# A change to a kernel

A Trainium2 kernel in raw Bass. Each change is traced through the code before it is run; then its result is given, and at the end why.

## The inputs

From the reference program:

~~~python
D_MODEL = 1024
BATCH = 1
SEQ = 256
DEPTH = 1
CHUNK = 64
Q_BLOCK = 128
RMS_EPS = 1e-6
ROPE_THETA = 10000.0
MAX_STREAM_OFFSET_CHUNKS = 512
DA_HEADS = 8
DA_HEAD_DIM = 64
DA_QK_WIDTH = DA_HEADS * 2 * DA_HEAD_DIM
DA_V_DIM = 2 * DA_HEAD_DIM
DA_V_WIDTH = DA_HEADS * DA_V_DIM
MLA_HEADS = 8
MLA_Q_RANK = 384
MLA_KV_RANK = 256
MLA_NOPE_DIM = 128
MLA_ROPE_DIM = 64
MLA_V_DIM = 128
MLA_QK_DIM = MLA_NOPE_DIM + MLA_ROPE_DIM
MLA_V_WIDTH = MLA_HEADS * MLA_V_DIM
IN_SPLITS = (DA_QK_WIDTH, DA_QK_WIDTH, DA_V_WIDTH, MLA_Q_RANK, MLA_KV_RANK, MLA_ROPE_DIM,
             D_MODEL, D_MODEL)
IN_COLS = sum(IN_SPLITS)
D_FF = ((8 * D_MODEL // 3 + 255) // 256) * 256
RET_HEADS = 8
RET_QK_DIM = 64
RET_V_DIM = 128
DSA_HEADS = 8
DSA_HEAD_DIM = 64
DSA_KV_LATENT = 128
IDX_HEADS = 8
IDX_DIM = 64
IDX_TOPK = 256
N_BUCKETS = 32
MAX_DISTANCE = 128
N_GROUPS = 4
EXPERTS_PER_GROUP = 4
N_EXPERTS = N_GROUPS * EXPERTS_PER_GROUP
EXPERT_FF = 256
EXPERT_TOPK = 2
MOE_BLOCK = 4096
def setup_inputs(seed=0):
    out = dict(first_inputs(seed))
    for name, value in second_inputs(seed + 1).items():
        if name != "x":
            out[name + "_2"] = value
    return out
def setup_inputs(seed=0):
    import zlib
    import numpy as np
    out = dict(_drawn_inputs(seed))
    spreads = {}
    factors = {'q_a_norm': 6.802,
     'kv_a_norm': 4.676,
     'b_ada_2': 8.0,
     'norm_mix_g_2': 5.597,
     'ret_gn_g_2': 8.0,
     'dsa_kv_norm_g_2': 8.0,
     'rel_bias_2': 6.849,
     'b_gate_2': 8.0,
     'norm_ffn_g_2': 5.275,
     'b_group_router_2': 8.0,
     'b_expert_router_2': 8.0}
    for name, (base, spread) in spreads.items():
        noise = np.random.default_rng([zlib.crc32(name.encode()), seed]).standard_normal(out[name].shape)
        drawn = base * np.exp(spread * noise) if base else spread * noise
        out[name] = __import__('jax').numpy.asarray(drawn.astype(out[name].dtype))
    for name, factor in factors.items():
        out[name] = (out[name] * factor).astype(out[name].dtype)
    return out
~~~

## The kernel

This version passes the check below. Parts that the changes do not touch are left out, as marked.

~~~python
from contextlib import ExitStack
import numpy as np
import concourse.bass as bass
from concourse import mybir
F32 = mybir.dt.float32
F32R = mybir.dt.float32r
I32 = mybir.dt.int32
ALU = mybir.AluOpType
ACT = mybir.ActivationFunctionType
AX = mybir.AxisListType
P = 128
D = 1024
S = 256
NT = S // P
# ... lines 15 to 33 left out
EW = 256
# ... lines 35 to 48 left out
JOBS = [("x1", D, EPS, 2, 2), ("cq", QR, EPS, 2, 2), ("ckv", KVR, EPS, 2, 2)]
# ... lines 50 to 70 left out
def shape_constants():
# ... lines 72 to 81 left out
    half = np.arange(32, dtype=np.float32)
# ... lines 83 to 94 left out
    x[:, X_COEF:X_COEF + 30] = np.array([row for _, row in CHOICES], np.float32).ravel()
    x[:, X_BASE:X_BASE + 10] = [base for base, _ in CHOICES]
# ... lines 97 to 131 left out
def plan_turns():
    order = [(f"x1.{g}", "dve") for g in range(4)]
# ... lines 134 to 184 left out
TURNS, TURN_NAMES = plan_turns()
# ... lines 186 to 246 left out
def two_blocks(nc, ins, consts, one_hot_d, small_d, lambda_d, router_d, rel_rows, out):
    ctx = ExitStack()
    with ctx:
# ... lines 250 to 297 left out
        sco = psum("sco", [P, 2, W])
        ident = cst[:, C_ID:C_ID + P]
# ... lines 300 to 305 left out
        xn, _ = carve(0, NT, D)
# ... lines 307 to 367 left out
        def columns_bank(number, g):
            return lin[:, 2 * (number % 2) + g, 0:S] if g < 2 else sco[:, g - 2, 0:S]
        act_s, _ = carve(4096, NT, EW)
        hid, _ = carve(4608, NT, EW)
        y_bank = [[lin[:, 2, :], lin[:, 3, :]], [sco[:, 0, :], sco[:, 1, :]]]
# ... lines 373 to 379 left out
        ss_at = sum(n for _, n in cols.values())
# ... lines 381 to 416 left out
        x_in = [sem(f"x_rows{t}_landed") for t in range(NT)]
# ... lines 418 to 546 left out
        def _(sp):
# ... lines 548 to 550 left out
            def load(name, col=None, shift=0, first=None, looped=False, parts=None):
# ... lines 552 to 554 left out
                for part in range(-(-nk // UK)):
# ... lines 556 to 560 left out
                    where = slice(c0, c0 + width) if col is None else bass.ds(col, width)
# ... lines 562 to 647 left out
            sp.dma_start(x[:, 0, :], ins["x"][0, 0:P, :]).then_inc(x_in[0], 16)
# ... lines 649 to 651 left out
            sp.dma_start(x[:, 1, :], ins["x"][0, P:S, :]).then_inc(x_in[1], 16)
# ... lines 653 to 667 left out
            for name in BLOCK_NAMES[BLOCK_NAMES.index("in6"):BLOCK_NAMES.index("pb1") + 1]:
                _, u0, units, _, _ = BLOCKS[name]
# ... lines 670 to 719 left out
        def _(pool):
# ... lines 721 to 764 left out
            norm_jobs("x1", "x1")
            pool.tensor_scalar(st("half_r"), stat[:, jobs["x1"][1] + 2:jobs["x1"][1] + 4], 0.5, None, ALU.mult)\
# ... lines 767 to 860 left out
        def _(act):
# ... lines 862 to 888 left out
            def split_to(n):
                while split_at[0] < min(n, N_UNITS):
                    split(split_at[0])
                    split_at[0] += 1
# ... lines 893 to 903 left out
            def split_ahead(n):
                ended = []
                for _ in range(n):
# ... lines 907 to 910 left out
            def evacuate(name):
                number, u0, units, _, _ = BLOCKS[name]
# ... lines 913 to 928 left out
                for t in range(NT):
# ... lines 930 to 933 left out
                    elif kind == "in" and n < 6:
                        i = act.activation(qkv[:, t, n * W:(n + 1) * W], lin[:, bank + t, :], ACT.Copy,
                                           scale=rstd("x1", t))
                    elif kind == "in":
                        c, w = (n - 6) * W, IN1[n][1]
                        i = act.activation(lat[:, t, c:c + w], lin[:, bank + t, 0:w], ACT.Copy, scale=rstd("x1", t))
# ... lines 940 to 952 left out
            def block_loop(first, pairs, target, scale=lambda t: 1.0, start=None):
                number, u0, units, _, _ = BLOCKS[first]
# ... lines 955 to 971 left out
                with act.Fori(1, pairs) as i:
                    pair(i, True)
                split_at[0] = u0 + LEAD + 8 * pairs
                unit_at[0] += 8 * pairs
            def bank_of(name):
                return turn[:, TURNS[name][0] % 2, :]
            def turned_hi(name, hi, k0, nk):
                act.wait_ge(turned, TURNS[name][0] + 1)
                src = bank_of(name)[:, 0:nk * S].rearrange("p (k n) -> p k n", k=nk)
                act.activation(hi[:, k0:k0 + nk, :], src, ACT.Copy).then_inc(turn_hi, 1)
            def rows_hi_bank(label, g, scale=1.0):
                act.wait_ge(turned, TURNS[f"{label}.{g}"][0] + 1)
                act.activation(a_hi[:, 4 * (g % 2):4 * (g % 2) + 4, g // 2 * P:(g // 2 + 1) * P],
                               bank_of(f"{label}.{g}").rearrange("p (k n) -> p k n", k=4), ACT.Copy, scale=scale)\
                    .then_inc(turn_hi, 1)
            def rows_hi(label, t, scale=1.0):
                for g in (2 * t, 2 * t + 1):
                    rows_hi_bank(label, g, scale)
            def turned_copy(name, targets):
                act.wait_ge(turned, TURNS[name][0] + 1)
                for dst, src, scale in targets:
                    i = act.activation(dst, src, ACT.Copy, scale=scale)
                i.then_inc(freed["act"], 1)
            def squares(name, sources):
                for a, src in enumerate(sources):
                    if sq_at[0]:
                        act.wait_ge(sq_act, sq_at[0])
                    sq_at[0] += 1
                    junk = act_junk[:, 0:int(np.prod(src.shape[1:]))]
                    if len(src.shape) == 3:
                        junk = junk.rearrange("p (a n) -> p a n", a=src.shape[1])
                    act.activation(junk, src, ACT.Square, accum_out=ss(name, a)).then_inc(sq_act, 1)
            def exps(n, comps):
                act.wait_ge(masked, n + 1)
                if n >= 2:
                    act.wait_ge(mixed, n - 1)
                for j in range(comps):
                    for t in range(NT):
                        c = slice(0, P) if t == 0 else slice(P, SC_W)
                        k = 4 * (n % 2) + 2 * t + j
                        dst = probs[:, n % 2, j, c]
                        if comps == 2:
                            src = sco[:, j, c]
                        elif n < 2 * HEADS:
                            src = sco[:, n % 2, c]
                        else:
                            src = dst
                        i = act.activation(dst, src, ACT.Exp, bias=st("nmax", k, 1), accum_out=st("rsum", k, 1))
                i.then_inc(expd, 1)
            def probs_out(name, i, before):
                if i >= 2:
                    act.wait_ge(turned, TURNS[f"{before}{i - 2}"][0] + 1)
                turned_copy(name, [(probs_t[:, i % 2, :], bank_of(name)[:, 0:SC_W], 1.0)])
            def gained_hi(g):
                act.wait_ge(turned, TURNS[f"x1.{g}"][0] + 1)
                for k in range(4):
                    kt = 4 * (g % 2) + k
                    i = act.activation(a_hi[:, kt, g // 2 * P:(g // 2 + 1) * P], bank_of(f"x1.{g}")[:, k * P:(k + 1) * P],
                                       ACT.Copy, scale=gain_col[:, kt:kt + 1])
                i.then_inc(turn_hi, 1)
            act.wait_ge(pool_step, 1)
# ... lines 1033 to 1046 stand in the diff
                    act.activation(c_col[:, :], probs[:, 0, 0, 0:DK], ACT.Silu).then_inc(silu_c, 1)
                    act.activation(router_hi[:, :, :], router[:, :, :], ACT.Copy).then_inc(route_hi, 1)
                if k == 2:
                    act.wait_ge(angles, 1)
                    act.activation(trig[:, 0:2, :, :].rearrange("p a t n -> p (a t n)"), mix[:, 0:P], ACT.Sin)\
                        .then_inc(sines, 1)
                if k == 4:
                    act.wait_ge(lam_in, 1)
                    act.activation(st("lam", 2, 2), st("lam", 0, 2), ACT.Exp).then_inc(lam_exp, 1)
                if k == 3:
                    act.wait_ge(rstd_ready, 1)
                    act.wait_ge(half_ready, 1)
            block_loop("in0", 2, qkv, lambda t: rstd("x1", t), start_step)
            fill(0, "in7")
            act.wait_ge(evac["act"], BLOCKS["in7"][4])
            squares("cq", [lat[:, t, 0:QR] for t in range(NT)])
            squares("ckv", [lat[:, t, QR:QR + KVR] for t in range(NT)])
            fill(0, "in4")
            fill(2)
            turned_copy("bv", [(probs_t[0:HEADS, 1, :], bank_of("bv")[0:HEADS, 0:SC_W], 1.0)])
            turned_hi("cl.0", b_hi, 0, 2)
            turned_hi("cl.1", b_hi, 2, 2)
            fill(1)
            turned_hi("cl.2", b_hi, 4, 1)
            def ada_out(n0, n1):
                for n in range(n0, n1):
                    turned_copy(f"ad{n}", [(mod[:, n * W:(n + 1) * W], bank_of(f"ad{n}"), 1.0)])
            def shift_copied(n0, n1):
                for n in range(n0, n1):
                    act.wait_ge(shift_summed, n + 1)
                    act.activation(mod[:, n * W:(n + 1) * W], sco[:, n % 2, :], ACT.Copy).then_inc(shift_out, 1)
            def q_and_k_out(name, h, scale):
                b = bank_of(name)
                turned_copy(name, [(qk_t[:, h, 0:S], b[:, 0:S], scale), (qk_t[:, h, S:2 * S], b[:, S:2 * S], 1.0)])
            q_and_k_out("qk0", 0, DA_HD ** -0.5)
            q_and_k_out("qk1", 1, DA_HD ** -0.5)
            fill(0, "in5")
            for i in range(HEADS + 2):
                if i + 2 < HEADS:
                    q_and_k_out(f"qk{i + 2}", i + 2, DA_HD ** -0.5)
                ended = split_ahead(DA_FILL[i][0])
                if i == HEADS + 1:
                    turned_hi("oa.1", a_hi, 2, 2)
                ended += split_ahead(DA_FILL[i][1])
                if i < HEADS:
                    exps(i, 2)
                if i == 2:
                    act.wait_ge(bv_in, 16)
                if 1 <= i <= HEADS:
                    probs_out(f"dap{i - 1}", i - 1, "dao")
                for name in ended:
                    evacuate(name)
                if i >= 2:
                    act.wait_ge(turned, TURNS[f"dao{i - 2}"][0] + 1)
                    squares(f"da{i - 2}", [bank_of(f"dao{i - 2}")[:, P * t:P * t + P] for t in range(NT)])
                if i == HEADS:
                    turned_hi("oa.0", a_hi, 0, 2)
                for name in split_ahead(DA_FILL[i][2]):
                    evacuate(name)
            scale = MLA_QK ** -0.5
            turned_hi("oa.2", a_hi, 4, 2)
            for g in range(2):
                act.wait_ge(rope_turned, g + 1)
                act.activation(va[0][:, g * W:(g + 1) * W], sco[:, g, :], ACT.Copy, scale=scale)\
# ... lines 1111 to 1175 left out
            def mlp(name, label, n, scale=lambda t: 1.0):
                u = BLOCKS[name][1]
                turn0 = TURNS[f"{label}0"][0]
# ... lines 1179 to 1220 left out
            squares("ffn.1", [sco[:, 0:2, :]])
# ... lines 1222 to 1261 left out
            for i in range(HEADS):
# ... lines 1263 to 1265 left out
                act.activation(probs[:, i % 2, 0, :], sco[:, i % 2, 0:SC_W], ACT.Relu).then_inc(relud, 1)
# ... lines 1267 to 1396 left out
            act.activation(mix[0:20, 0:S], sco[0:20, 0, 0:S], ACT.Copy).then_inc(routed_out, 1)
# ... lines 1398 to 1465 left out
        def _(dve):
# ... lines 1467 to 1489 left out
            def split_to(n):
                while split_at[0] < min(n, N_UNITS):
                    split(split_at[0])
                    split_at[0] += 1
# ... lines 1494 to 1501 left out
            def evacuate(name):
                number, u0, units, _, _ = BLOCKS[name]
# ... lines 1504 to 1539 left out
            def merge_last(name, gate, label, next_block, count):
# ... lines 1541 to 1545 left out
                rows_lo(label, 0, 0.5)
# ... lines 1547 to 1549 left out
                rows_lo(label, 1, 0.5)
# ... lines 1551 to 1595 left out
            def rows_lo_bank(label, g, scale=None):
# ... lines 1597 to 1599 left out
                src = bank_of(f"{label}.{g}").rearrange("p (k n) -> p k n", k=4)
                if scale is None:
                    i = dve.tensor_tensor(a_lo[part], src, a_hi[part].bitcast(F32), ALU.subtract)
                else:
                    i = dve.scalar_tensor_tensor(out=a_lo[part], in0=src, scalar=scale, in1=a_hi[part].bitcast(F32),
                                                 op0=ALU.mult, op1=ALU.subtract)
                i.then_inc(freed["dve"], 1)
            def rows_lo(label, t, scale=None):
                for g in (2 * t, 2 * t + 1):
                    rows_lo_bank(label, g, scale)
            def wait_norm(name):
                dve.wait_ge(rstd_ready, jobs[name][0] + 1)
            def rotate1(v, t, groups, out=None):
                rotate(dve, step, tmp, v, trig[:, 0, t, :], trig[:, 1, t, :], trig[:, 2, t, :], groups, out)
            def row_maxima(n, comps):
                dve.wait_ge(scored, n + 1)
                b = slice(0, 2) if comps == 2 else slice(n % 2, n % 2 + 1)
                late = sco[0:CHUNK, b, :].rearrange("p j (b c) -> p j b c", c=S)[:, :, :, CHUNK:P]
                step(dve.memset(late, NEG))
                maxima(n, comps, sco[:, b, 0:SC_W])
            def maxima(n, comps, s):
                k = 4 * (n % 2)
                for t in range(NT):
                    c = slice(0, P) if t == 0 else slice(P, SC_W)
                    i = dve.tensor_reduce(st("nmax", k + 2 * t, comps), s[:, :, c], AX.X, ALU.max, negate=True)
                i.then_inc(masked, 1)
            def rows_normalised(n):
                dve.wait_ge(expd, n + 1)
                k = 4 * (n % 2)
                step(dve.reciprocal(st("rinv", k, 4)[:, 0:4:2], st("rsum", k, 4)[:, 0:4:2]))
                for t, c in ((0, slice(0, P)), (1, slice(P, SC_W))):
                    p = probs[:, n % 2, 0, c]
                    i = dve.tensor_scalar(p, p, st("rinv", k + 2 * t, 1), None, ALU.mult)
                i.then_inc(mixed, 1)
            def gained(t, gain):
                return dve.tensor_tensor(xn[:, t, :], x[:, t, :], gain, ALU.mult)
            def modulated(name, t, shift):
                wait_norm(f"{name}.{t}")
                dve.scalar_tensor_tensor(out=xn[:, t, :], in0=xn[:, t, :], scalar=rstd(name, t), in1=shift,
                                         op0=ALU.mult, op1=ALU.add).then_inc(xn_ready, 1)
            def weighted(t, banks, gain, name=None):
                for n in range(2):
                    if name is not None:
                        dve.wait_ge(sq_act, jobs[f"{name}.{t}"][5] + min(0, n + 1 - jobs[f"{name}.{t}"][4]))
                    step.mark(dve.tensor_tensor(xn[:, t, n * W:(n + 1) * W], banks[n], gain[:, n * W:(n + 1) * W],
                                                ALU.mult))
            def add_normed(name, t):
                wait_norm(f"{name}.{t}")
                step.wait()
                dve.scalar_tensor_tensor(out=x[:, t, :], in0=xn[:, t, :], scalar=rstd(name, t), in1=x[:, t, :],
                                         op0=ALU.mult, op1=ALU.add).then_inc(x_ready, 1)
            def gained_lo(g):
                turn_pairs[0] += 1
                dve.wait_ge(turn_hi, turn_pairs[0])
                for k in range(4):
                    kt = 4 * (g % 2) + k
                    part = (slice(None), kt, slice(g // 2 * P, (g // 2 + 1) * P))
                    i = dve.scalar_tensor_tensor(out=a_lo[part], in0=bank_of(f"x1.{g}")[:, k * P:(k + 1) * P],
                                                 scalar=gain_col[:, kt:kt + 1], in1=a_hi[part].bitcast(F32),
                                                 op0=ALU.mult, op1=ALU.subtract)
                i.then_inc(freed["dve"], 1)
            dve.wait_ge(gain_turned, 1)
            dve.tensor_copy(gain_col[:, :], sco[:, 0, 0:DK]).then_inc(gain_ready, 1)
# ... lines 1663 to 1673 stand in the diff
            kmul = tmp[:, 0, 0:P]
            for t in range(NT):
                for a in range(2):
                    step.mark(dve.tensor_scalar(mix[:, 64 * a + 32 * t:64 * a + 32 * t + 32],
                                                cst[:, C_FREQ:C_FREQ + 32], st("pos", t, 1), None, ALU.mult))
            step.wait()
            step.mark(dve.tensor_scalar(kmul[:, 0:64], half, 1.0 / (2 * np.pi), 0.25, ALU.mult, ALU.add))
            step.mark(dve.tensor_scalar(kmul[:, 64:128], two, 1.0 / (2 * np.pi), None, ALU.mult))
            step.wait()
            step(dve.tensor_scalar(kmul, kmul, ROUND, None, ALU.add))
            step(dve.tensor_scalar(kmul, kmul, ROUND, None, ALU.subtract))
            for part in TWO_PI_PARTS:
                step(dve.scalar_tensor_tensor(out=whole, in0=kmul, scalar=-part, in1=whole, op0=ALU.mult,
                                              op1=ALU.add))
            step(dve.tensor_scalar(half, half, float(np.float32(np.pi / 2)), None, ALU.add))
            dve.tensor_scalar(whole, whole, 3.1415925, -3.1415925, ALU.min, ALU.max).then_inc(angles, 1)
            def start_step(k):
                if k == 3:
                    dve.wait_ge(consts_in, 96)
                    for a in range(2):
                        lq, lk = (probs[:, 1, 0, 128 * a + 64 * b:128 * a + 64 * b + 64] for b in range(2))
                        step(dve.tensor_tensor(tmp[:, 1, 0:64], lq, lk, ALU.mult))
                        i = dve.tensor_reduce(st("lam", a, 1), tmp[:, 1, 0:64], AX.X, ALU.add)
                        if a == 0:
                            step(i)
                        else:
                            i.then_inc(lam_in, 1)
                elif k == 5:
                    dve.wait_ge(route_hi, 1)
                    dve.tensor_tensor(router_lo[:, :, :], router[:, :, :], router_hi[:, :, :].bitcast(F32),
                                      ALU.subtract).then_inc(route_lo, 1)
                elif k == 4:
                    dve.wait_ge(sines, 1)
                    step(dve.tensor_scalar(trig[:, 2, :, :], trig[:, 1, :, :], -1.0, None, ALU.mult))
                    cst_sin2 = cst[:, C_SIN2:C_SIN2 + 64].rearrange("p (t n) -> p t n", t=NT)
                    step(dve.tensor_scalar(trig[:, 3, :, :], cst_sin2, -1.0, None, ALU.mult))
                    dve.nop().then_inc(tables_ready, 1)
                elif k == 6:
                    dve.wait_ge(lam_exp, 1)
                    step(dve.tensor_tensor(st("lam", 4, 1), st("lam", 3, 1), st("lam", 2, 1), ALU.subtract))
                    step(dve.tensor_scalar(st("lam", 5, 1), st("lam", 4, 1), -LAMBDA_INIT, None, ALU.add))
                    step(dve.tensor_scalar(small[:, SM_DA:SM_DA + P], small[:, SM_DA:SM_DA + P], 1.0 - LAMBDA_INIT,
                                           None, ALU.mult))
                elif k == 7:
                    dve.wait_ge(silu_c, 1)
                    dve.wait_ge(bias_in, 16)
            block_loop("in0", 2, None, start_step)
            fill(0, "in4")
            for name, at, n, gain in (("cq", 0, QR, SM_CQ), ("ckv", QR, KVR, SM_CKV)):
                wait_norm(name)
                for t in range(NT):
                    i = dve.scalar_tensor_tensor(out=lat[:, t, at:at + n], in0=lat[:, t, at:at + n],
                                                 scalar=rstd(name, t), in1=small[:, gain:gain + n], op0=ALU.mult,
                                                 op1=ALU.mult)
                    i.then_inc(lat_ready, 1)
            fill(2)
            turned_lo("cl.0", b_hi, b_lo, 0, 2)
            turned_lo("cl.1", b_hi, b_lo, 2, 2)
            fill(1)
            turned_lo("cl.2", b_hi, b_lo, 4, 1)
            fill(0, "in5")
# ... lines 1735 to 1975 left out
            for i in range(HEADS + 3):
                if i < HEADS:
                    dve.wait_ge(ret_scored, i + 1)
                    dve.wait_ge(decay, i + 1)
                    dve.scalar_tensor_tensor(out=probs_t[:, i % 2, :], in0=sco[:, i % 2, 0:SC_W],
# ... lines 1981 to 2004 left out
            def biased(i):
# ... lines 2006 to 2010 left out
                dve.scalar_tensor_tensor(out=probs[:, h, 0, :], in0=sco[:, h, 0:SC_W], scalar=64 ** -0.5,
# ... lines 2012 to 2136 left out
            b = sco[:, 1, 0:40].rearrange("p (t n) -> p t n", t=NT)
# ... lines 2138 to 2159 left out
            step(dve.tensor_scalar(large, sco[:, 1, 64:68], P + 0.5, None, ALU.is_gt))
# ... lines 2161 to 2169 left out
            dve.tensor_copy(member[:, 8:16], sco[:, 0, 0:8]).then_inc(dve_step, 1)
# ... lines 2171 to 2243 left out
            def by_choice_of(first, terms):
                n = terms[0][2]
                out = gate_out[:, :, first:first + n]
                for a, (at, scalar, _) in enumerate(terms):
# ... lines 2248 to 2317 left out
        def _(pe):
# ... lines 2319 to 2337 left out
            def column_unit(name, part):
                number, u0, units, _, _ = BLOCKS[name]
# ... lines 2340 to 2346 left out
                        i = three(columns_bank(number, g), wh[:, k, c], wl[:, k, c], a_hi[:, kt, :], a_lo[:, kt, :],
                                  kt == 0, kt == DK - 1)
                i.then_inc(used, 1)
            def product_unit(name, part, shift=0, first=None, tokens=(0, 1)):
                if name in ("jn6", "jn7"):
                    return column_unit(name, part)
                if name in pair_of:
                    pairs_freed(f"{pair_of[name]}.{part}")
                if name == "pb0":
                    pairs_freed(f"mo{2 * part + 1}")
                number, u0, units, _, _ = BLOCKS[name]
                if first is not None:
                    number, u0 = first
                nk_all, width = LOADS[name][3], LOADS[name][2]
                u = u0 + part
                pe.wait_ge(lo_ready, u + 1 + shift)
                hi, lo, k0 = left(name)
                wh = w_hi[:, u % NSLOT, :].rearrange("p (k n) -> p k n", k=UK)
                wl = w_lo[:, u % NSLOT, :].rearrange("p (k n) -> p k n", k=UK)
                for k in range(min(UK, nk_all - part * UK)):
                    kt = part * UK + k
                    start, stop = kt == 0, kt == nk_all - 1
                    for t in tokens:
                        c = slice(t * P, (t + 1) * P)
                        i = three(lin[:, 2 * (number % 2) + t, 0:width], hi[:, k0 + kt, c], lo[:, k0 + kt, c],
                                  wh[:, k, 0:width], wl[:, k, 0:width], start, stop)
                if 1 in tokens:
                    i.then_inc(used, 1)
                return i
            def unit_operands(name, part):
                number, u0, units, _, _ = BLOCKS[name]
                hi, lo, k0 = left(name)
                wh, wl = (v[:, (u0 + part) % NSLOT, :].rearrange("p (k n) -> p k n", k=UK) for v in (w_hi, w_lo))
                return 2 * (number % 2), hi[:, k0:, :], lo[:, k0:, :], wh, wl, u0 + part, units * UK
            def unit_high(name, part, t):
                bank, hi, lo, wh, wl, u, nk_all = unit_operands(name, part)
                pe.wait_ge(hi_ready, u + 1)
                for k in range(UK):
                    kt = part * UK + k
                    pe.matmul(lin[:, bank + t, :], hi[:, kt, t * P:(t + 1) * P], wh[:, k, :], start=kt == 0, stop=False)
            def unit_rest(name, part, t):
                bank, hi, lo, wh, wl, u, nk_all = unit_operands(name, part)
                pe.wait_ge(lo_ready, u + 1)
                c = slice(t * P, (t + 1) * P)
                for k in range(UK):
                    kt = part * UK + k
                    pe.matmul(lin[:, bank + t, :], hi[:, kt, c], wl[:, k, :], start=False, stop=False)
                    i = pe.matmul(lin[:, bank + t, :], lo[:, kt, c], wh[:, k, :], start=False, stop=kt == nk_all - 1)
                if t == 1:
                    i.then_inc(used, 1)
                return i
            def turned_block(name, label, *rows_from, first_done=None):
                if name != "xo0":
                    bank_free(name)
                def high(part, t):
                    if part % 2 == 0:
                        pe.wait_ge(turn_hi, HI_MADE[f"{label}.{2 * t + part // 2}"])
                    unit_high(name, part, t)
                def rest(part, t):
                    if part % 2 == 0:
# ... lines 2407 to 2417 stand in the diff
                    rest(0, 0)
                    rest(1, 0)
                    high(3, 0)
                    rest(2, 0)
                    turn_second(label, *rows_from)
                i = rest(3, 0)
                if first_done is not None:
                    i.then_inc(first_done, 1)
                high(0, 1)
                high(1, 1)
                for part in range(4):
                    rest(part, 1)
                    if part < 2:
                        high(part + 2, 1)
                unit_at[0] += 4
            def block_by_rows(name, beside=None):
                bank_free(name)
                units = BLOCKS[name][2]
                for part in range(units):
                    i = product_unit(name, part, tokens=(0,))
                i.then_inc(first_rows, 1)
                for part in range(units):
                    product_unit(name, part, tokens=(1,))
                    if beside is not None and part == units - 2:
                        beside()
                unit_at[0] += units
            def fill(n, until=None):
                end = unit_at[0] + n if until is None else BLOCKS[until][1] + BLOCKS[until][2]
                while unit_at[0] < end:
                    for name in BLOCK_NAMES:
                        _, u0, units, _, _ = BLOCKS[name]
                        if u0 <= unit_at[0] < u0 + units:
                            if unit_at[0] == u0:
                                bank_free(name)
                            product_unit(name, unit_at[0] - u0)
                    unit_at[0] += 1
            def block_loop(first, pairs, label, *rows_from):
                number, u0, units, engine, count = BLOCKS[first]
                for before in BLOCK_NAMES[max(0, number - 2):number]:
                    pe.wait_ge(evac[BLOCKS[before][3]], BLOCKS[before][4])
                turned_block(first, label, *rows_from)
                for part in range(4):
                    product_unit(first, part, 0, (number + 1, u0 + 4))
                with pe.Fori(1, pairs) as i:
                    for j in range(2):
                        pe.wait_ge(evac[engine], i * 2 + (count - 2 + j))
                        for part in range(4):
                            product_unit(first, part, i * 8, (number + j, u0 + 4 * j))
                unit_at[0] += 8 * pairs - 4
            def turn_bank(name):
                number = TURNS[name][0]
                assert number == turn_at[0], (name, number, turn_at[0])
                turn_at[0] += 1
                if number >= 2:
                    _, engine, count = TURNS[TURN_NAMES[number - 2]]
                    pe.wait_ge(freed[engine], count)
                return turn[:, number % 2, :]
            def turn_all(name, sources):
                b = turn_bank(name)
                at = 0
                for src in sources:
                    n, m = src.shape[-1], src.shape[0]
                    i = pe.transpose(b[0:n, at:at + m], src, ident[0:m, 0:m])
                    at += m
                i.then_inc(turned, 1)
            def turn_rows(label, source, n_k=DK):
                for g in range(-(-n_k // 2)):
                    turn_all(f"{label}.{g}", [source(t, k) for k in range(2 * g, min(n_k, 2 * g + 2))
                                              for t in range(NT)])
            def turn_block(label, t, source, ready, count):
                if label == "x1":
                    pe.wait_ge(x_in[t], 16)
                else:
                    pe.wait_ge(ready, count + t)
                for g in (2 * t, 2 * t + 1):
                    turn_all(f"{label}.{g}", [col(source[:, t, :], k) for k in range(4 * (g % 2), 4 * (g % 2) + 4)])
            def turn_first(label, count, source=xn, ready=xn_ready):
                turn_block(label, 0, source, ready, count)
            def turn_second(label, count, source=xn, ready=xn_ready):
                turn_block(label, 1, source, ready, count)
            def pairs_freed(name):
                _, engine, count = TURNS[name]
                pe.wait_ge(freed[engine], count)
            def col(v, k, n=P):
                return v[:, k * n:(k + 1) * n]
            def scores(bank, q, k):
                pe.matmul(bank[:, 0:P], q[:, 0:P], k[:, 0:P], start=True, stop=True)
                return pe.matmul(bank[:, P:SC_W], q[:, P:S], k[:, 0:S], start=True, stop=True)
            def turn_probs(name, p):
                turn_all(name, [p[:, 0:P], p[:, P:2 * P], p[:, 2 * P:3 * P]])
            def weigh(name, p, v, width):
                b = turn_bank(name)
                pe.matmul(b[:, 0:width], p[:, 0:P], v[0], start=True, stop=True)
                pe.matmul(b[:, width:2 * width], p[:, P:2 * P], v[0], start=True, stop=False)
                pe.matmul(b[:, width:2 * width], p[:, 2 * P:3 * P], v[1], start=False, stop=True).then_inc(turned, 1)
            def weigh_columns(name, p, v):
                b = turn_bank(name)
                pe.matmul(b[:, 0:S], v[0], p[:, 0:S], start=True, stop=False)
                pe.matmul(b[:, P:S], v[1], p[:, S:S + P], start=False, stop=True).then_inc(turned, 1)
            def shift_sums(n0, n1):
                pe.wait_ge(ada_done, 2 * DK)
                for n in range(n0, n1):
                    if n >= 2:
                        pe.wait_ge(shift_out, n - 1)
                    pe.matmul(sco[:, n % 2, :], ones[:, :].broadcast_to([P, P]), mod[:, n * W:(n + 1) * W],
                              start=True, stop=True).then_inc(shift_summed, 1)
            def ada_sums(n0, n1):
                pe.wait_ge(ada_done, DK * ((n1 + 1) // 2))
# ... lines 2526 to 2537 stand in the diff
            pe.wait_ge(one_hot_in, 16)
            pe.wait_ge(consts_in, 96)
            b = turn_bank("bv")
            pe.matmul(b[0:HEADS, 0:SC_W], rel_bias[:, :], probs_t[0:BUCKETS, 0, :], start=True, stop=True)\
              .then_inc(turned, 1)
            pe.wait_ge(lat_ready, 2 * NT)
            for g in range(2):
                turn_all(f"cl.{g}", [col(lat[:, t, :], k) for k in (2 * g, 2 * g + 1) for t in range(NT)])
            fill(1)
            turn_all("cl.2", [col(lat[:, t, :], 4) for t in range(NT)])
            def turn_qk(h):
                turn_all(f"qk{h}", [qkv[:, t, c + h * P:c + (h + 1) * P] for c in (0, D) for t in range(NT)])
            def turn_heads(g):
                turn_all(f"oa.{g}", [head_out[:, t, k, :] for k in (2 * g, 2 * g + 1) for t in range(NT)])
            pe.wait_ge(roped_qk, 1)
            turn_qk(0)
            turn_qk(1)
            fill(0, "in5")
            for i in range(HEADS + 2):
                if i + 2 < HEADS:
                    turn_qk(i + 2)
                if i == 0:
                    pairs_freed("cl.2")
                fill(DA_FILL[i][0])
                if i == HEADS + 1:
                    turn_heads(1)
                if i < HEADS:
                    pe.wait_ge(freed["act"], TURNS[f"qk{i}"][2])
                    if i >= 1:
                        pe.wait_ge(expd, i)
                    for c, keys in ((slice(0, P), slice(S, S + P)), (slice(P, SC_W), slice(S, 2 * S))):
                        qt = slice(0, P) if c.start == 0 else slice(P, S)
                        for j in range(2):
                            rows_j = slice(DA_HD * j, DA_HD * (j + 1))
                            m = pe.matmul(sco[:, j, c], qk_t[rows_j, i, qt], qk_t[rows_j, i, keys], start=True, stop=True)
                    m.then_inc(scored, 1)
                fill(DA_FILL[i][1])
                if 1 <= i <= HEADS:
                    pe.wait_ge(mixed, i)
                    turn_probs(f"dap{i - 1}", mix)
                if i >= 2:
                    h = i - 2
                    pe.wait_ge(freed["act"], TURNS[f"dap{h}"][2])
                    if h == 0:
                        pe.wait_ge(evac["act"], BLOCKS["in5"][4])
                    weigh(f"dao{h}", probs_t[:, h % 2, :], [va[t][:, h * P:(h + 1) * P] for t in range(NT)], P)
                if i == HEADS:
                    turn_heads(0)
                fill(DA_FILL[i][2])
            qh = [qb[:, t, :].rearrange("p (h n) -> p h n", h=HEADS) for t in range(NT)]
            turn_heads(2)
            pe.wait_ge(roped, 1)
            pe.wait_ge(expd, HEADS)
            for g in range(2):
                for n in range(4):
                    i = pe.transpose(sco[:, g, n * P:(n + 1) * P], col(q_roped[n % 2], 2 * g + n // 2), ident)
                i.then_inc(rope_turned, 1)
            fill(1)
            pe.wait_ge(freed["dve"], TURNS["dao7"][2])
            turn_heads(3)
            b = turn_bank("kr")
            for t in range(NT):
                i = pe.transpose(b[:, t * P:(t + 1) * P], k_roped[t], ident)
            i.then_inc(turned, 1)
            pe.wait_ge(halves_clear, 2)
            def turn_mq(h):
                turn_all(f"mq{h}", [qh[t][:, h, 0:NOPE] for t in range(NT)]
# ... lines 2605 to 2609 left out
            for i in range(HEADS + 2):
                if i + 2 < HEADS:
                    turn_mq(i + 2)
                if i < HEADS:
# ... lines 2614 to 2619 left out
                    b = sco[:, n % 2, :]
# ... lines 2621 to 2638 left out
            def turn_x2(g):
                pe.wait_ge((x2_half, xn_ready)[g % 2], g // 2 + 1)
                turn_all(f"x2.{g}", [col(xn[:, g // 2, :], k) for k in range(4 * (g % 2), 4 * (g % 2) + 4)])
# ... lines 2642 to 2645 left out
            def mlp(name, label, n, rows_label):
                u = BLOCKS[name][1]
                turn0, _, freed0 = TURNS[f"{label}0"]
# ... lines 2649 to 2687 left out
                def last_down(e, u):
                    pe.wait_ge(turn_hi, HI_MADE[f"{label}{e}"])
# ... lines 2690 to 2712 left out
                def turn_hidden(e, shift_e=0):
                    pe.wait_ge(hid_ready, e + 1 + shift_e)
                    for k in range(2):
                        for t in range(NT):
                            at = k * S + t * P
                            i = pe.transpose(turn[:, 0, at:at + P], hid[:, t, k * P:(k + 1) * P], ident)
# ... lines 2719 to 2779 left out
            def turn_r(g):
                turn_all(f"rt{g}", [col(zz[:, t, c:c + W], g) for c in (RQ, RK) for t in range(NT)])
# ... lines 2782 to 2787 left out
            turn_all("lt", [zz[:, t, DKV:DKV + P] for t in range(NT)])
# ... lines 2789 to 2798 left out
            turn_all("dt4", [probs_t[:, t, 0:P] for t in range(NT)] + [zz[:, t, DKV:DKV + P] for t in range(NT)])
# ... lines 2800 to 2802 left out
            for i in range(HEADS):
# ... lines 2804 to 2806 left out
                scores(sco[:, i % 2, :], idq_t[r, i // 2, :], idk_t[r, 0:S]).then_inc(idx_scored, 1)
                fill(IDX_FILL[i])
            for i in range(HEADS + 1):
                if i == 0:
                    fill(RET_FILL[0])
                if i < HEADS:
# ... lines 2813 to 2819 left out
                    b = sco[:, i % 2, :]
# ... lines 2821 to 2828 left out
            def sparse_scores(i):
# ... lines 2830 to 2832 left out
                scores(sco[:, i % 2, :], idq_t[r, 4 + i // 2, :], idk_t[r, S:2 * S]).then_inc(scored, 1)
            def turn_kept(g):
                turn_all(f"re.{g}", [col(zz[:, t, RV:RV + D], k) for k in (2 * g, 2 * g + 1) for t in range(NT)])
# ... lines 2836 to 2900 left out
            def turn_v(g):
                pe.wait_ge(v_rows, g + 1)
                turn_all(f"v.{g}", [col(xn[:, g // 2, :], k) for k in range(4 * (g % 2), 4 * (g % 2) + 4)])
# ... lines 2904 to 2909 left out
            def route():
                for k in range(DK):
                    if k % 4 == 0:
                        pairs_freed(f"v.{2 + k // 4}")
                    m = three(sco[0:20, 0, 0:S], router_hi[:, k, :], router_lo[:, k, :], a_hi[:, k, :], a_lo[:, k, :],
                              k == 0, k == DK - 1)
                m.then_inc(routed, 1)
            def route_turn():
                pe.wait_ge(routed_out, 1)
                for t in range(NT):
                    m = pe.transpose(sco[:, 1, t * 20:t * 20 + 20], mix[0:20, t * P:(t + 1) * P], ident[0:20, 0:20])
                m.then_inc(routed, 1)
            def count_groups():
# ... lines 2923 to 2926 left out
                pe.matmul(sco[:, 1, 64:68], every, first, start=True, stop=False)
                pe.matmul(sco[:, 1, 64:68], every, second, start=False, stop=True).then_inc(routed, 1)
                pe.matmul(sco[:, 0, 0:4], before, first, start=True, stop=True)
                pe.matmul(sco[:, 0, 4:8], every, first, start=True, stop=False)
                pe.matmul(sco[:, 0, 4:8], before, second, start=False, stop=True).then_inc(routed, 1)
# ... lines 2932 to 2952 left out
            def first_turn(t):
                pe.wait_ge(hid_ready, N_FFN + t + 1)
                for k in range(2):
                    at = k * S + t * P
                    i = pe.transpose(turn[:, 0, at:at + P], hid[:, t, k * P:(k + 1) * P], ident)
# ... lines 2958 to 3007 left out
            def side(p, step):
                for name in SIDE.get((p, step), ()):
# ... lines 3010 to 3026 left out
                    elif name.startswith("spread"):
                        pe.wait_ge(side_free, n)
                        t = int(name[6:])
                        for q in range(n_small):
                            c = slice(q * P, (q + 1) * P)
                            i = pe.transpose(b[:, c], place[:, t, c].bitcast(F32), ident)
# ... lines 3033 to 3085 left out
            def last_turn(t):
                pe.wait_ge(hid_ready, N_FFN + N_EXP + 1 + t)
                for k in range(2):
                    at = k * S + t * P
                    i = pe.transpose(turn[:, 0, at:at + P], hid[:, t, k * P:(k + 1) * P], ident)
                i.then_inc(turned, 1)
            def expert_turn(p):
# ... lines 3093 to 3096 left out
                for k in range(2):
                    for t in range(tokens):
                        at = (k * tokens + t) * P
                        i = pe.transpose(turn[:, 0, at:at + P], hid[:, t, k * P:(k + 1) * P], ident)
# ... lines 3101 to 3206 left out
~~~

## The check

Each version is built for the chip and then run in the instruction-level simulator with its race detector on. The run must end, and the outputs must be finite and agree with the reference within bounds. A version can fail by a data race, a semaphore race, a deadlock, NaN or inf, wrong values, a read of memory that it has not written, or a refusal by the build. The simulator fills memory that was never written with NaN and refuses most reads of bytes that still belong to an earlier tile.

## Change 1, to the kernel above

~~~diff
--- before.py
+++ after.py
@@ -1033,14 +1033,15 @@
             act.activation(st("route", 30, 1), st("neg_half", 0, 1), ACT.Copy)
             act.wait_ge(gain_ready, 1)
             gained_hi(0)
-            split_to(1)
+            split_to(2)
             gained_hi(1)
+            gained_hi(2)
+            split_to(3)
+            gained_hi(3)
             split_to(4)
             for t in range(NT):
                 act.wait_ge(x_in[t], 16)
             squares("x1", [x[:, t, :] for t in range(NT)])
-            gained_hi(2)
-            gained_hi(3)
             def start_step(k):
                 if k == 3:
                     act.wait_ge(consts_in, 96)
@@ -1663,11 +1664,12 @@
             dve.wait_ge(gain_ready, 1)
             dve.nop().then_inc(rows_used, 1)
             gained_lo(0)
-            split_to(1)
+            split_to(2)
             gained_lo(1)
+            gained_lo(2)
+            split_to(3)
+            gained_lo(3)
             split_to(4)
-            gained_lo(2)
-            gained_lo(3)
             dve.wait_ge(tables_in, 32)
             step(dve.tensor_copy(st("pos"), pos_i[:, :]))
             half, two, whole = mix[:, 0:64], mix[:, 64:128], mix[:, 0:128]
@@ -2407,11 +2409,16 @@
                         pairs_freed(f"{label}.{2 * t + part // 2}")
                     return unit_rest(name, part, t)
                 if label == "x1":
-                    for part in range(3):
-                        high(part, 0)
-                        rest(part, 0)
-                    turn_second(label, *rows_from)
-                    high(3, 0)
+                    for half in range(2):
+                        for t in range(NT):
+                            if (half, t) in ((0, 1), (1, 0)):
+                                pe.wait_ge(x_in[1], 16)
+                                turn_all(f"x1.{2 + half}", [col(x[:, 1, :], 4 * half + k) for k in range(4)])
+                            for part in (2 * half, 2 * half + 1):
+                                high(part, t)
+                                rest(part, t)
+                    unit_at[0] += 4
+                    return
                 else:
                     for part in range(3):
                         high(part, 0)
@@ -2526,12 +2533,17 @@
                 for n in range(n0, n1):
                     pe.matmul(turn_bank(f"ad{n}"), ones[:, :].broadcast_to([P, P]), mod[:, n * W:(n + 1) * W],
                               start=True, stop=True).then_inc(turned, 1)
+            def keep_clock(n):
+                for _ in range(n):
+                    pe.matmul(sco[:, 1, 0:P], ident, ident, start=True, stop=True)
             pe.wait_ge(ident_in, 16)
+            keep_clock(4)
             pe.wait_ge(x_in[0], 16)
             turn_all("x1.0", [col(x[:, 0, :], k) for k in range(4)])
             pe.wait_ge(rows_in[0], 16)
             pe.transpose(sco[:, 0, 0:DK], rows[0:DK, 0, 0:P], ident[0:DK, 0:DK]).then_inc(gain_turned, 1)
             turn_all("x1.1", [col(x[:, 0, :], k) for k in range(4, 8)])
+            keep_clock(8)
             block_loop("in0", 2, "x1", 0, x)
             fill(0, "in4")
             fill(2)
~~~

### Trace

1. Hunks in order.
 - ACT prologue: `split_to(1)` becomes 2. `gained_hi(2)`, `split_to(3)` and `gained_hi(3)` move ahead of `split_to(4)` and `squares("x1", ...)`. Touched: `a_hi`, `turned`, `turn_hi`, unit splits 0 to 3.
 - DVE prologue: the same rearrangement for `gained_lo` and `split_to`. Touched: `a_lo`, `freed["dve"]`.
 - PE `turned_block`, label "x1": a half by row-tile order replaces the old one, with its own `turn_all`, an own `unit_at[0] += 4` and a `return`. Touched: `turn` banks 0 and 1, `lin` banks 0 and 1, `used`.
 - PE prologue: `keep_clock` adds 4 and then 8 matmuls of `ident` by `ident` into `sco[:, 1, 0:P]`.

2. New PE order. (half 0, t 0): units 0 and 1 on rows 0. (0,1): `pe.wait_ge(x_in[1], 16)`, turn x1.2, units 0 and 1 on rows 1. (1,0): turn x1.3, units 2 and 3 on rows 0. (1,1): units 2 and 3 on rows 1. `turn_bank` asserts `number == turn_at[0]`; the plan starts with x1.0 to x1.3, and the turns come as 0, 1, 2, 3. The sources are `x[:, 1, :]` columns 0-3, then 4-7, the same as `turn_second` with `source` x. The second x1 turn needs no further wait for its source, since `x_in[1]` was met once.

3. Do the units read the right columns? `high(part, t)` waits for `x1.{2*t + part//2}`: (0,0) is x1.0, (0,1) x1.2, (2,0) x1.1, (2,1) x1.3. `gained_hi(2)` writes `a_hi` kt 0..3, columns 128..255, as (0,1) and (1,1) read. `gained_hi(3)` writes kt 4..7 of those columns, as (2,1) and (3,1) read. `rest` waits at even parts on `pairs_freed` of the same name, that is `freed["dve"]` at 1, 3, 2, 4, each raised by the last instruction of the matching `gained_lo`. Parts 1 and 3 share the group of the part before. Every operand has its producer's wait.

4. Can a turn bank be overwritten while still read? x1.2 goes to bank 0 and waits for `freed["dve"]` 1 from `gained_lo(0)`. That one began only at `turn_hi` 1, so ACT's read of bank 0 had ended too. x1.3 goes to bank 1 and waits for 2, from `gained_lo(1)`, which itself waited for `turn_hi` 2. Whoever takes number 4 waits for the engine count of x1.2, still 3. PE writing one bank while ACT or DVE reads the other is no collision; the Trainium skill's PSUM page ties it to one bank and quadrant.

5. Is there a circular wait? Follow it.
 - ACT: `gained_hi(0)` needs `turned` 1, then splits 0 and 1, `gained_hi(1)` needs `turned` 2. PE does both turns before `block_loop`, and the bank rule starts only at number 2.
 - PE (0,0): `hi_ready` 1 and 2, `lo_ready` 1 and 2, `turn_hi` 1, `freed` 1. ACT and DVE both reach `split_to(2)` before any later turn. DVE `gained_lo(0)` needs only `turn_hi` 1.
 - PE turns x1.2: `turned` 3. ACT `gained_hi(2)` runs: `turn_hi` 3. DVE `gained_lo(1)` and `gained_lo(2)` take `turn_hi` 2 and 3 from `turn_pairs`: `freed` 3.
 - PE (0,1) completes and turns x1.3: `turned` 4. ACT has done `split_to(3)`, then `gained_hi(3)`: `turn_hi` 4. DVE has done `split_to(3)`, then `gained_lo(3)`: `freed` 4.
 - PE (1,0): unit 2 has `hi_ready` 3 and `lo_ready` 3; unit 3 needs 4, from the `split_to(4)` that follows `gained_hi(3)` and `gained_lo(3)`. Those needed only `turned` 4, already given.
 No wait points back. The split bodies are left out; in the base all of units 0 to 3 were split before `squares` and before `gained_hi(2)`, so they do not depend on either.

6. `squares("x1", ...)` now comes after `gained_hi(3)`. Does anything needed by step 5 depend on it? Its consumer is Pool's `norm_jobs("x1", "x1")`, which feeds `rstd_ready`. ACT waits for that in `start_step`, later. DVE's printed prologue waits on `tables_in`, not on it. The `x_in` waits before it are kept. The delay costs time only.

7. Accumulation. Rows 0 go to `lin[:, 0, :]` and rows 1 to `lin[:, 1, :]`, separate 2 KiB banks when W is 512 fp32. `start=kt == 0` occurs at part 0 for each t, before any other matmul of that bank, and `stop` at part 3's last low product. Two groups stay open at once, but the skill's zero region is one bank, so neither clears the other. Transposes to `turn` and anything on `sco` are in other banks.

8. `used` counting: `unit_rest` increments at `t == 1`. The new order gives it for units 0, 1, 2, 3 in order, four in total. Unit 0's increment comes when rows 0 have already read it, so refilling the slot is safe: matmuls complete in program order, as the skill's TensorE page states. The count of 4 implies both `lin` banks are complete. The `return` skips the common tail; its `unit_at[0] += 4` is repeated and `block_loop` uses neither a return value nor `first_done`. ACT and DVE also leave `split_at` at 4, as before the loop.

9. `keep_clock`: are its operands legal and written? `ident` is `cst[:, C_ID:C_ID + P]`, 128 by 128, and `pe.wait_ge(ident_in, 16)` precedes the first call. The output is 128 fp32 columns of one bank in PSUM, `start=True` and `stop=True`. No semaphore is attached.

10. Could `sco[:, 1]` clash? DVE's `tensor_copy(gain_col[:, :], sco[:, 0, 0:DK])` may run during the second eight, but it reads bank 0 while PE writes bank 1. The gain transpose sits in bank 0 and is not cleared. Later users of bank 1 in the printed lines, such as `shift_sums`, the scores and `rope_turned`, are PE writes first, with `start=True`, and the readers wait on semaphores raised by those later PE instructions. In-order completion puts `keep_clock` before them. The prologue has no printed write of `sco` by ACT or DVE.

11. Names: `turn_all` and `col` are defined before `turned_block` is called; the PE-local loop name `half` is separate from DVE's. The `else` after the returning branch keeps its whole body.

12. Weighing: no fault was found. The riskiest new access is the x1.3 transpose into turn bank 1 ahead of unit 2, closed by `pe.wait_ge(freed[engine], count)` in `turn_bank`, which stands on `gained_lo(1)`. The unprinted split bodies leave a little doubt. The forecast is that the version passes with unchanged values.

Verdict before the run: it passes the check (chance of passing: 90 in 100).

### Result

The version passed the check. It also gave the right result on a Trainium2 chip.

## Why change 1 passed

A near version deadlocked:

~~~text
DeadlockException: Deadlock detected!
simulate(): machine quiescent with 37 timeline(s) still parked — deadlock:
  core 0 I-1411: parked on SemWait { wait: SyncWait { sync_type: semaphore, id: 117, ant_name: Some("turn_bank_filled"), wait_mode: sem_ge_imm, wait_value: Some(4), wait_reg: None }, receive_overhead_ns: 8 }
  core 0 I-3126: parked on SemWait { wait: SyncWait { sync_type: semaphore, id: 120, ant_name: Some("turned_hi_ready"), wait_mode: sem_ge_imm, wait_value: Some(4), wait_reg: None }, receive_overhead_ns: 7 }
[cut]
~~~

From that version to this one:

~~~diff
--- before.py
+++ after.py
@@ -2412,5 +2412,5 @@
                     for half in range(2):
                         for t in range(NT):
-                            if t == 1:
+                            if (half, t) in ((0, 1), (1, 0)):
                                 pe.wait_ge(x_in[1], 16)
                                 turn_all(f"x1.{2 + half}", [col(x[:, 1, :], 4 * half + k) for k in range(4)])
~~~

The easiest place to break is the order of the x1.3 turn on PE against unit 3's split. ACT runs `gained_hi(3)` before `split_to(4)`, and `gained_hi(3)` waits for `turned` 4, which only the x1.3 turn raises. DVE runs `gained_lo(3)` before its own `split_to(4)`, waiting for `turn_hi` 4. PE's `unit_high` for part 3, rows 0 waits for `hi_ready` 4, and `unit_rest` for `lo_ready` 4. PE must therefore issue the x1.3 turn before the (half 1, t 0) trip reaches part 3. The condition `if (half, t) in ((0, 1), (1, 0)):` does that.

In the near version, `if t == 1:` put that turn at (1, 1), after the trip that needs unit 3. Its message shows waits for `turn_bank_filled` 4 and `turned_hi_ready` 4, which match `gained_hi(3)` and `gained_lo(3)`. PE's own parked wait is cut from the message; from the code it is likely the one for unit 3's split.

The rule comes from the code: each engine runs its waits in order, so a turn placed behind a wait that depends on it never runs. The bank reuse at x1.3 is closed by `pe.wait_ge(freed[engine], count)`, met through `gained_lo(1)`.

The trace in hindsight. The forecast was right. Step 5 decided it: it followed x1.3 to `turned` 4, then `turn_hi` 4, then `split_to(4)`, and placed the turn before the trip that needs unit 3. That is the exact edge the near version reversed. Step 12 instead named bank reuse as the riskiest access; that is a real hazard, closed as stated, but not the one the near version exposed. Steps 5 and 6 rested on the left-out bodies of `split` and `norm_jobs`, and step 7 on the unprinted value of W. The passing run settles the doubt about the split bodies for this order, and the right result was also seen on the chip.

To carry over. When an engine's operand preparation is moved behind a hand-off from the matrix engine, check that the matrix engine issues that hand-off before its first wait on anything prepared after it, on every trip of the reordered loop.
